# A change to a kernel

A Trainium2 kernel in raw Bass. Each change is traced through the code before it is run; then its result is given, and at the end why.

## The inputs

From the reference program:

~~~python
D_MODEL = 1024
BATCH = 1
SEQ = 128
DEPTH = 2
DEC_BATCH = 1
DEC_SEQ = 512
PAST_LEN = 128
GRID_W = 64
D_SSM = 1024
HEAD_DIM_SSM = 64
N_HEADS_SSM = D_SSM // HEAD_DIM_SSM
N_GROUPS_SSM = 4
D_STATE = 128
D_CONV = 5
SSD_CHUNK = 128
CONV_DIM = D_SSM + 2 * N_GROUPS_SSM * D_STATE
D_GMLP = 1024
N_GROUPS_GMLP = 8
GMLP_GROUP_DIM = D_GMLP // N_GROUPS_GMLP
GMLP_CHUNK = 128
IN_SIZES = (CONV_DIM, D_SSM, 2 * N_HEADS_SSM, D_GMLP, D_GMLP, D_GMLP, D_MODEL, D_MODEL)
D_IN = CONV_DIM + D_SSM + 2 * N_HEADS_SSM + 3 * D_GMLP + 2 * D_MODEL
EPS = 1e-6
kernel_name = 'hybrid_ssd_gmlp_diffusion_step'
_drawn_inputs = setup_inputs
def setup_inputs(seed: int = 0) -> dict:
    key = jax.random.key(seed)
    ks = jax.random.split(key, 24)
    nrm = jax.random.normal
    f32 = jnp.float32
    dt_lo = CONV_DIM + D_SSM
    dt_hi = dt_lo + 2 * N_HEADS_SSM
    w_in = nrm(ks[5], (DEPTH, D_MODEL, D_IN), f32) * D_MODEL ** -0.5
    w_in = w_in.at[:, :, dt_lo:dt_hi].multiply(0.1)
    dt_init = jnp.exp(jax.random.uniform(ks[8], (DEPTH, 2, N_HEADS_SSM), f32,
                                         np.log(1e-3), np.log(1e-1)))
    dt_bias = dt_init + jnp.log(-jnp.expm1(-dt_init))
    return {
        'x_prompt': nrm(ks[0], (BATCH, SEQ, D_MODEL), f32),
        'x_sample': nrm(ks[1], (DEC_BATCH, DEC_SEQ, D_MODEL), f32),
        'state_ssm': 0.5 * nrm(ks[2], (DEC_BATCH, DEPTH, 2, N_HEADS_SSM, HEAD_DIM_SSM, D_STATE), f32),
        'c': nrm(ks[3], (DEC_BATCH, D_MODEL), f32),
        'c_ctx': nrm(ks[4], (D_MODEL,), f32),
        'w_ada': nrm(ks[6], (DEPTH, D_MODEL, 3 * D_MODEL), f32) * 0.5 * D_MODEL ** -0.5,
        'b_ada': 0.01 * nrm(ks[7], (DEPTH, 3 * D_MODEL), f32),
        'norm_w': 1.0 + 0.1 * nrm(ks[9], (DEPTH, D_MODEL), f32),
        'w_in': w_in,
        'conv_w': nrm(ks[10], (DEPTH, D_CONV, CONV_DIM), f32) * D_CONV ** -0.5,
        'conv_b': 0.01 * nrm(ks[11], (DEPTH, CONV_DIM), f32),
        'dt_bias': dt_bias,
        'a_log': jnp.log(jax.random.uniform(ks[12], (DEPTH, 2, N_HEADS_SSM), f32, 1.0, 16.0)),
        'd_skip': 1.0 + 0.1 * nrm(ks[13], (DEPTH, N_HEADS_SSM), f32),
        'ssm_norm_w': 1.0 + 0.1 * nrm(ks[14], (DEPTH, D_SSM), f32),
        'w_out_m': nrm(ks[15], (DEPTH, D_SSM, D_MODEL), f32) * D_SSM ** -0.5,
        'sgu_ln_w': 1.0 + 0.1 * nrm(ks[16], (DEPTH, D_GMLP), f32),
        'sgu_ln_b': 0.1 * nrm(ks[17], (DEPTH, D_GMLP), f32),
        'w_sp': nrm(ks[18], (DEPTH, N_GROUPS_GMLP, GMLP_CHUNK, GMLP_CHUNK), f32) * GMLP_CHUNK ** -0.5,
        'b_sp': 1.0 + 0.1 * nrm(ks[19], (DEPTH, N_GROUPS_GMLP, GMLP_CHUNK), f32),
        'w_out_g': nrm(ks[20], (DEPTH, D_GMLP, D_MODEL), f32) * D_GMLP ** -0.5,
        'w_out': nrm(ks[21], (DEPTH, D_MODEL, D_MODEL), f32) * D_MODEL ** -0.5,
        'final_norm_w': 1.0 + 0.1 * nrm(ks[22], (D_MODEL,), f32),
    }
def setup_inputs(seed=0):
    import zlib
    import numpy as np
    out = dict(_drawn_inputs(seed))
    spreads = {}
    factors = {'conv_b': 2.886,
     'd_skip': 12.576,
     'sgu_ln_w': 5.518,
     'sgu_ln_b': 4.897,
     'b_sp': 5.325,
     'ssm_norm_w': 2.768}
    for name, (base, spread) in spreads.items():
        noise = np.random.default_rng([zlib.crc32(name.encode()), seed]).standard_normal(out[name].shape)
        drawn = base * np.exp(spread * noise) if base else spread * noise
        out[name] = __import__('jax').numpy.asarray(drawn.astype(out[name].dtype))
    for name, factor in factors.items():
        out[name] = (out[name] * factor).astype(out[name].dtype)
    return out
~~~

## The kernel

This version passes the check below. Parts that the changes do not touch are left out, as marked.

~~~python
from contextlib import ExitStack
import concourse.bass as bass
from concourse import mybir
P = 128
DEPTH, DM = 2, 1024
KC = DM // P
CTX, LAT = 128, 512
TOK = CTX + LAT
HALF = TOK // 2
GW, GH = 64, LAT // 64
NCH = TOK // P
NH, HD, NG = 16, 64, 4
HPG = NH // NG
GC = HPG * HD
TAPS = 5
PAD = TAPS // 2
CW = CTX + PAD + LAT
LAT0 = CTX + PAD
RAW = CW + 2 * PAD
PITCH = (RAW + 7) // 8 * 8
# ... lines 21 to 31 stand in the diff
        return 17 + V_AT.index(p)
    if p >= T_OUT or p < T_G:
# ... lines 34 to 43 left out
AXX = mybir.AxisListType.X
# ... lines 45 to 62 left out
JOBS_FIRST = [(0, q, h) for q in (1, 0) for h in (0, 1)]
NF = len(JOBS_FIRST)
JOBS_LATER = [(0, 2, 0), (0, 2, 1)] + [(1, q, h) for q in (1, 0, 2) for h in (0, 1)]
# ... lines 66 to 87 left out
class Chain:
    def __init__(self, eng, sem):
        self.eng, self.sem, self.n = eng, sem, 0
    def mark(self, ins):
        ins.then_inc(self.sem, 1)
        self.n += 1
        return self.n
    def wait(self, n=None):
        self.eng.wait_ge(self.sem, self.n if n is None else n)
    def link(self, ins):
        self.mark(ins)
        self.wait()
def build(nc, xT, wts, wada, cT, bada, normw, finalw, ssmw, convw, dtb, alog, dskip, lnw, lnb,
# ... lines 101 to 104 left out
    def region(nbytes):
        at = pos[0]
# ... lines 107 to 109 left out
    def place(name, shape, at, dt=F32):
        return nc.alloc_sbuf_tensor_at(name, shape, dt, offset=at)
    def new(name, shape, dt=F32):
        n = 4
        for s in shape[1:]:
            n *= s
        return place(name, shape, region(n), dt)
    ACTB = KC * TOK * 4
# ... lines 118 to 122 left out
    w_hi = new("w_hi", [P, 2, KC * P], F32R)
    w_lo = new("w_lo", [P, 2, KC * P], F32R)
# ... lines 125 to 130 left out
    p_lo = place("p_lo", [P, KC, TOK + 2], r_uz, F32R)
# ... lines 132 to 138 left out
    xr = place("xr", [P, KC, TOK], r_x)
# ... lines 140 to 142 left out
    p_hi = place("p_hi", [P, KC, TOK + 2], r_bc, F32R)
    r_t = region(ACTB)
    ym_hi = place("ym_hi", [P, KC, TOK], r_t, F32R)
    raw = place("raw", [P, 2, PITCH], r_t)
# ... lines 147 to 152 stand in the diff
    gm = place("gm", [P, 2, 2, P], r_t + 16384)
    yab = place("yab", [P, 2, HPG, HD], r_t + 18432)
    scan_tmp = place("scan_tmp", [P, DM], r_t + 4096)
    wsp_sb = place("wsp_sb", [P, 8, P], r_t + 8192)
# ... lines 157 to 162 left out
    c_buf = [place(f"c_buf{i}", [P, TOK], r_c + i * TOK * 4) for i in range(5)]
    xw = place("xw", [P, 2, 2, HPG, HD], r_c + 2 * TOK * 4)
    bt = place("bt", [P, 2, P], r_c + 2 * TOK * 4 + 4096)
# ... lines 166 to 172 stand in the diff
    tm = place("tm", [P, NCH, 64], r_a1)
    ex = place("ex", [P, 6, NCH, NH], r_a1 + 1280)
    ncf = place("ncf", [P, NCH, NH], r_a1 + 3200)
    ebs = place("ebs", [P, NCH, NH], r_a1 + 3520)
# ... lines 177 to 181 left out
    ident = new("ident", [P, P])
    ones = new("ones", [P, P])
    c_sb = new("c_sb", [P, KC, 2])
    sc = new("sc", [P, 2, KC, 2])
    mods = new("mods", [P, DEPTH * 3, 2, KC])
    amul = new("amul", [P, DEPTH, 2, KC])
    bada_sb = new("bada_sb", [P, DEPTH * 3, KC])
    normw_sb = new("normw_sb", [P, DEPTH, KC])
# ... lines 190 to 196 stand in the diff
    dskip_sb = new("dskip_sb", [P, DEPTH, NH])
    lnw_sb = new("lnw_sb", [P, DEPTH, KC])
    bst = new("bst", [P, NCH, 12])
    mv = new("mv", [P, NCH, 2])
    rv = new("rv", [P, NCH, 1])
    rst = new("rst", [P, 2, NCH])
    eps_sb = new("eps_sb", [P, 1])
    warm = new("warm", [P, 1])
# ... lines 205 to 210 stand in the diff
        return ctx.enter_context(nc.semaphore(name))
    w_landed = [sem("w_landed0"), sem("w_landed1")]
    w_split, tile_done, w_go = sem("w_split"), sem("tile_done"), sem("w_go")
    acc_free = [sem("acc_free0"), sem("acc_free1")]
    consts_in, consts_made, x_in = sem("consts_in"), sem("consts_made"), sem("x_in")
# ... lines 216 to 219 left out
    pre_in = [sem(f"pre_in{i}") for i in range(2 * NF)]
    row_mm, row_out, job_read = sem("row_mm"), sem("row_out"), sem("job_read")
    c_in, ct_ready, sc_ready = sem("c_in"), sem("ct_ready"), sem("sc_ready")
    sq_ready, sq_used, ssq_ready, stat_ready = sem("sq_ready"), sem("sq_used"), sem("ssq_ready"), sem("stat_ready")
    root_ready, rstd_ready, rbc_ready = sem("root_ready"), sem("rstd_ready"), sem("rbc_ready")
    hpre_ready, hhi_ready, h_ready = sem("hpre_ready"), sem("hhi_ready"), sem("h_ready")
    dte_arg, dte_ready = sem("dte_arg"), sem("dte_ready")
    dtu_ready, dtl_ready = sem("dtu_ready"), sem("dtl_ready")
    ea_ready, diag_ready, ea_mm = sem("ea_ready"), sem("diag_ready"), sem("ea_mm")
# ... lines 229 to 231 left out
    pads_ready, cv_ready, cvt_ready, conv_done = sem("pads_ready"), sem("cv_ready"), sem("cvt_ready"), sem("conv_done")
# ... lines 233 to 242 left out
    ry_ready, gt_ready, mg_ready, mhi_ready, mh_ready = sem("ry_ready"), sem("gt_ready"), sem("mg_ready"), sem("mhi_ready"), sem("mh_ready")
    amul_ready, rs_ready = sem("amul_ready"), sem("rs_ready")
# ... lines 245 to 250 stand in the diff
    def ada_first(n):
        return ada_pre[:, n, :, :] if n < 4 * NF - 1 else ada_st[:, 0, :, :]
    def acc_of(t):
        return acc[t % 2]
# ... lines 255 to 262 left out
    def evacuated(eng, t):
        eng.wait_ge(acc_free[t % 2], t // 2 + 1)
    def halves(buf):
        return buf[:, 0:TOK].rearrange("p (b n) -> p b n", b=2)
    block = ctx.enter_context(nc.Block())
    @block.sync
    def _(sp):
        def weight(t, slot):
            src = wts[t // N_TILES * N_TILES + weight_at(t % N_TILES), :, :]
            sp.dma_start(w_st[:, slot, :], src).then_inc(w_landed[slot], 16)
        def ada(n):
            if n >= 2:
                sp.wait_ge(ada_used, n - 1)
            L, q, hf = JOBS_LATER[n // 4]
            sp.dma_start(ada_st[:, n % 2, :, :], wada[L, q, hf, n % 4, :, :, :]).then_inc(ada_in[n % 2], 16)
# ... lines 278 to 291 stand in the diff
        for t in range(2, DEPTH * N_TILES):
            L, p = divmod(t, N_TILES)
            sp.wait_ge(w_split, t - 1)
            weight(t, t % 2)
            j = (p - T_G - 5) // 2
            if 0 <= j < KC and p == T_G + 2 * j + 5:
                evacuated(sp, L * N_TILES + T_G + 2 * j + 1)
                sp.dma_start(mga_dram[:, j, :], c_buf[(1, 4)[j % 2]][:, :]).then_inc(mga_out[j % 2], 16)
            if p == T_ZM + 5:
                sp.wait_ge(tile_done, L * N_TILES + T_ZM)
                for half in mga_out:
                    sp.wait_ge(half, 16 * KC // 2 * (L + 1))
                sp.dma_start(mga[:, :, :], mga_dram).then_inc(mga_in, 16)
            for i in range(len(ADA_AT[L])):
                if p == (ADA_AT[L][i - 2] + 4 if i >= 2 else T_ZM + 3):
                    if i == 0:
                        sp.wait_ge(y_ready, NU * (L + 1))
                    ada(ADA_BASE[L] + i)
        for k in range(KC):
            sp.wait_ge(fin_ready, k + 1)
            sp.dma_start(yT[:, k, :], xr[:, k, :]).then_inc(out_done, 16)
        sp.wait_ge(out_done, 16 * KC)
        sp.wait_ge(st_stored, 32 * NG * DEPTH)
        sp.wait_ge(x_stored, 16)
    @block.gpsimd
    def _(pool):
        own = Chain(pool, s_pool)
        nc.gpsimd.memset(tri[:, :, :], 1.0)
        nc.gpsimd.memset(maskb[:, :], 1.0)
        nc.gpsimd.memset(ident[:, :], 0.0)
        nc.gpsimd.memset(ones[:, :], 1.0)
        own.link(nc.gpsimd.memset(eps_sb[:, :], EPS))
        for d in range(2):
            nc.gpsimd.affine_select(out=tri[:, d, :], in_=tri[:, d, :], compare_op=ALU.is_ge, fill=0.0,
                                    base=-d, pattern=[[1, P]], channel_multiplier=-1)
        nc.gpsimd.affine_select(out=maskb[:, :], in_=maskb[:, :], compare_op=ALU.is_ge, fill=0.0,
                                base=0, pattern=[[-1, P]], channel_multiplier=1)
        nc.gpsimd.affine_select(out=ident[:, :], in_=ident[:, :], compare_op=ALU.not_equal, fill=1.0,
                                base=0, pattern=[[-1, P]], channel_multiplier=1).then_inc(consts_made, 1)
        def split(slot, landed, done):
            pool.wait_ge(w_landed[slot], landed)
            if done is not None:
                pool.wait_ge(tile_done, done)
                pool.sem_inc(w_go, 1)
            nc.gpsimd.tensor_copy(w_hi[:, slot, :], w_st[:, slot, :]).then_inc(s_pool, 1)
        def split_lo(slot, n):
            pool.wait_ge(s_pool, n)
            nc.gpsimd.tensor_tensor(w_lo[:, slot, :], w_st[:, slot, :], f(w_hi[:, slot, :]),
                                    ALU.subtract).then_inc(w_split, 1)
# ... lines 341 to 349 left out
    def _(pe):
        mm = nc.tensor.matmul
        def tile(t, hi, lo, ready=None, hooks=(), more=0):
            pe.wait_ge(w_split, t + 1)
            if t >= 2:
                pe.wait_ge(acc_free[t % 2], t // 2)
            a, s = acc_of(t), t % 2
            for k in range(KC):
                cols = slice(k * P, (k + 1) * P)
                for n, (w, x) in enumerate(((w_hi, hi), (w_lo, hi), (w_hi, lo))):
                    if ready is not None and n != 1:
                        pe.wait_ge(ready[n // 2], 8 * ready[2] + k + 1)
                    for hf in range(2):
                        n1 = HALF + hf * more
                        last = mm(a[:, hf, 0:n1], w[:, s, cols], x[:, k, hf * HALF:hf * HALF + n1],
                                  start=(k == 0 and n == 0), stop=(k == KC - 1 and n == 2))
                if k == KC - 1:
                    last.then_inc(tile_done, 1)
# ... lines 368 to 373 stand in the diff
            for v in range(2):
                for j in range(4):
# ... lines 376 to 378 left out
        def first_mm(n):
            pe.wait_ge(sc_ready, 1)
            at = 4 * n
# ... lines 382 to 399 stand in the diff
            for c in range(NCH):
                last = mm(X[0][:, c:c + 1], ssq[:, P * c:P * (c + 1)], ones[:, 0:1], start=True, stop=True)
            last.then_inc(stat_ready, 1)
# ... lines 403 to 419 left out
        def transposes(src, n):
            if n > 1:
                pe.wait_ge(tp_out, n - 1)
            for c in range(NCH):
                last = nc.tensor.transpose(xcols((X[0], X[1]), c), src(c), ident[:, :])
            last.then_inc(tp_ready, 1)
# ... lines 426 to 433 stand in the diff
                mm(X[3][:, 0:32 * DEPTH], ones[0:32, :], ea_diag[:, :, :].rearrange("p l h -> p (l h)"),
                   start=True, stop=True).then_inc(ea_mm, 1)
# ... lines 436 to 445 left out
        def a_burst(L, a):
            if a > 0:
# ... lines 448 to 454 left out
                cols = slice(0, GC) if c == 1 else slice(GC, 2 * GC) if c == NCH - 1 else slice(0, 2 * GC)
# ... lines 456 to 463 left out
        def b_burst(L, b):
            base = NU * L
            if b >= 2:
# ... lines 467 to 480 left out
                if c > 0:
                    cg = bc[:, 4 + g, off:off + P]
                    cols = slice(g * GC, (g + 1) * GC)
# ... lines 484 to 514 left out
        def y_transposes(L, j):
# ... lines 516 to 518 left out
                pe.wait_ge(y2_ready, 8 * L + j)
            for c in range(NCH):
# ... lines 521 to 536 stand in the diff
            def x_transposes(j):
# ... lines 538 to 544 stand in the diff
                                "v": lambda: v_transposes(n), "pbb": lambda: pbb_products(L),
                                "sp": lambda: spatial(L, n), "b": lambda: b_burst(L, n)}[what]()
# ... lines 547 to 568 stand in the diff
                tile(T0 + p, *h, hooks=within(p))
                tile(T0 + p + 1, yg_hi, yg_lo, ready=(yghi_ready, yg_ready, L) if j == 0 else None,
                     hooks=within(p + 1))
# ... lines 572 to 574 left out
            for j in range(8):
# ... lines 576 to 581 left out
                tile(T0 + p + 1, ym_hi, ym_lo, ready=(ymhi_ready, ym_ready, L) if j == 0 else None,
                     hooks=[(5, lambda: stat_bc(2 * L + 1))] if j == 0 else [])
            for j in range(8):
                tile(T0 + T_OUT + j, mh_hi, mh_lo, ready=(mhi_ready, mh_ready, L) if j == 0 else None,
                     hooks=[(6, lambda: stat_part(2 * L + 2))] if j == 7 else [])
# ... lines 587 to 591 left out
    def _(act):
        own = Chain(act, s_act)
        A = nc.scalar.activation
        def free(t, ins):
            ins.then_inc(acc_free[t % 2], 1)
        def pieces(a, dst_ctx, dst_lat, L, parts=P):
            n0 = (HALF - CTX) // GW
            if L % 2 == 0:
                lat = dst_lat.rearrange("p (r w) -> p r w", w=GW)
            else:
                lat = dst_lat.rearrange("p (w r) -> p r w", r=GH)
            return [(dst_ctx, a[0:parts, 0, 0:CTX]),
                    (lat[:, 0:n0, :], a[0:parts, 0, CTX:HALF].rearrange("p (r w) -> p r w", w=GW)),
                    (lat[:, n0:GH, :], a[0:parts, 1, 0:HALF].rearrange("p (r w) -> p r w", w=GW))]
        def root(n):
            if n % 2 == 1 or n == 0:
                act.wait_ge(stat_ready, n + 1)
                A(rst[:, 0, :], X[0][:, 0:NCH], ACT.Sqrt, scale=1.0 / DM, bias=eps_sb[:, 0:1]).then_inc(root_ready, 1)
            else:
                act.wait_ge(sum_ready, n // 2)
                A(rst[:, 0, :], rst[:, 0, :], ACT.Sqrt, scale=1.0 / DM, bias=eps_sb[:, 0:1]).then_inc(root_ready, 1)
# ... lines 613 to 615 left out
        def rs_copy(n):
            act.wait_ge(rbc_ready, n + 1)
            A(c_buf[4][:, CTX:TOK], X[0][:, :], ACT.Copy)
            A(c_buf[4][:, 0:CTX], X[1][:, 0:P], ACT.Copy).then_inc(rs_ready, 1)
        def warm_root():
            own.link(A(warm[:, :], eps_sb[:, :], ACT.Sqrt))
        def square(n, k, src):
# ... lines 623 to 626 left out
            A(c_buf[2 + k % 2][:, :], src, ACT.Square).then_inc(sq_ready, 1)
        def tp_copy(dst, n):
            act.wait_ge(tp_ready, n)
            A(dst[:, 1:NCH, :], X[0][:, :].rearrange("p (c n) -> p c n", n=P), ACT.Copy)
            A(dst[:, 0, :], X[1][:, 0:P], ACT.Copy).then_inc(tp_out, 1)
        act.wait_ge(c_in, 16)
        A(sc[:, 0, :, :], c_sb[:, :, :], ACT.Tanh, scale=0.5).then_inc(ct_ready, 1)
        def row_copy(n):
# ... lines 635 to 652 stand in the diff
                act.wait_ge(hpre_ready, 8 * L + k + 1)
                for v, cols in ((0, slice(0, CTX)), (1, slice(CTX, TOK))):
                    last = A(h_hi[:, k, cols], h_pre[:, k, cols], ACT.Identity, bias=mods[:, 3 * L, v, k:k + 1])
                last.then_inc(hhi_ready, 1)
            def dt_exp():
                act.wait_ge(dte_arg, L + 1)
                A(dtx[:, 0, :, :], dtx[:, 0, :, :], ACT.Exp, scale=-1.0).then_inc(dte_ready, 1)
            def dt_log():
                act.wait_ge(dtu_ready, L + 1)
                A(dtx[:, 2, :, :], dtx[:, 1, :, :], ACT.Ln).then_inc(dtl_ready, 1)
# ... lines 663 to 696 stand in the diff
                    n = NU * L + a
                    act.wait_ge(s_mm, n)
                    cols = slice(g * GC, (g + 1) * GC)
                    if c == 0:
                        if g > 0 or L > 0:
                            act.wait_ge(st_stored, 32 * (NG * L + g))
                        A(ctx_st[:, :], X[3][:, :], ACT.Copy).then_inc(s_out, 1)
# ... lines 704 to 713 left out
                if a < NU:
# ... lines 715 to 718 left out
                    A(bt[:, a % 2, :], X[2][:, 0:P], ACT.Copy).then_inc(bt_ready, 1)
# ... lines 720 to 725 left out
            def conv_tanh(i):
                n = NCONV * L + i
                act.wait_ge(cv_ready, n + 1)
                if n > 0:
                    act.wait_ge(conv_done, n)
                A(cvt[:, 0:CW], cv[:, i % 2, 0:CW], ACT.Tanh).then_inc(cvt_ready, 1)
            def copies(p):
                for k, what, n in stands(p):
                    if what == "x":
                        x_copy(n)
                    elif what == "v":
# ... lines 737 to 746 stand in the diff
                        act.wait_ge(tmT_ready, L + 1)
                    elif j == 1:
# ... lines 749 to 767 stand in the diff
                else:
                    act.wait_ge(pads_ready, L + 1)
                for dst, src in pieces(acc_of(t), *raw_row(i), L):
                    last = A(dst, src, ACT.Copy)
                free(t, last)
                if i == (4, 5)[L]:
# ... lines 774 to 778 left out
                    A(ex[:, :, :, :], ex[:, :, :, :], ACT.Exp).then_inc(ex_ready, 1)
# ... lines 780 to 784 left out
                if L > 0 and i == 2:
                    conv_tanh(1)
                    dt_log()
# ... lines 788 to 793 stand in the diff
            act.dma_start(pbb[:, :, :].rearrange("p g n -> p (g n)"), bsp[L:L + 1, :].partition_broadcast(P))\
                .then_inc(wsp_in, 16)
# ... lines 796 to 802 left out
            for what, n in order_act():
                if what == "a":
                    a_copies(n)
                elif what == "root":
                    act.wait_ge(vvar, L + 1)
                    A(rv[:, :, :], mv[:, :, 1:2], ACT.Sqrt, bias=eps_sb[:, 0:1]).then_inc(vroot, 1)
# ... lines 809 to 830 left out
                else:
# ... lines 832 to 837 left out
                    if n < NU:
# ... lines 839 to 842 left out
                        for h in range(HPG):
                            j = HPG * g + h
                            last = A(dmat[:, n % 2, h, :], cum_bc[n % 2][:, 0, h, :], ACT.Identity,
                                     bias=ncf[:, c, j:j + 1])
                            last = A(cum_bc[n % 2][:, 1, h, :], cum_bc[n % 2][:, 1, h, :], ACT.Identity,
                                     bias=ebs[:, c, j:j + 1])
# ... lines 849 to 902 left out
    def _(dve):
        own = Chain(dve, s_dve)
        TT, STT, TS = nc.vector.tensor_tensor, nc.vector.scalar_tensor_tensor, nc.vector.tensor_scalar
        def free(t, ins):
            ins.then_inc(acc_free[t % 2], 1)
        def per_head(ap, w):
            return ap.unsqueeze(2).broadcast_to([P, ap.shape[1], w])
        def ada(n):
            job, part = n // 4, n % 4
            src = ada_st[:, n % 2, :, :]
# ... lines 913 to 929 left out
        def job_out(n):
            L, q, hf = (JOBS_FIRST + JOBS_LATER)[n]
            dve.wait_ge(ada_mm, n + 1)
            cols = slice(4 * hf, 4 * hf + 4)
            total = X[2][:, 0:8].rearrange("p (v j) -> p v j", v=2)
            if n >= NF:
                total = job_sum[:, :, :]
                for v in range(2):
                    last = nc.vector.tensor_reduce(total[:, v, :], X[2 + v][:, :].rearrange("p (j n) -> p j n", n=P),
                                                   AXX, ALU.add)
                own.link(last)
            TT(mods[:, 3 * L + q, :, cols], total,
               bada_sb[:, 3 * L + q, cols].unsqueeze(1).broadcast_to([P, 2, 4]), ALU.add).then_inc(job_read, 1)
            dve.wait_ge(job_read, n + 1)
            if q == 1 and hf == 1:
                STT(out=amul[:, L, :, :], in0=mods[:, 3 * L + 1, :, :], scalar=1.0,
                    in1=normw_sb[:, L, :].unsqueeze(1).broadcast_to([P, 2, KC]),
                    op0=ALU.add, op1=ALU.mult).then_inc(amul_ready, 1)
                dve.wait_ge(amul_ready, L + 1)
        def add_square(n, k):
            dve.wait_ge(sq_ready, 8 * n + k + 1)
            src = c_buf[2 + k % 2][:, :]
# ... lines 952 to 955 left out
            else:
                ins.then_inc(ssq_ready, 1)
# ... lines 958 to 974 stand in the diff
                last = nc.vector.memset(raw[:, :, at:at + PAD], 0.0)
            last.then_inc(pads_ready, 1)
            SEG = ((0, slice(0, CTX), X[1][:, 0:CTX]), (1, slice(CTX, TOK), X[0][:, 0:LAT]))
            def h_low(k):
                dve.wait_ge(hhi_ready, 8 * L + k + 1)
                for v, cols, r in SEG:
                    last = STT(out=h_lo[:, k, cols], in0=h_pre[:, k, cols], scalar=mods[:, 3 * L, v, k:k + 1],
                               in1=f(h_hi[:, k, cols]), op0=ALU.add, op1=ALU.subtract)
                last.then_inc(h_ready, 1)
            def before(k):
                for v, cols, r in SEG:
                    last = STT(out=h_pre[:, k, cols], in0=xr[:, k, cols], scalar=amul[:, L, v, k:k + 1],
# ... lines 987 to 1012 stand in the diff
                TT(rst[:, 0, :], rst[:, 0, :], X[0][:, 8:8 + NCH], ALU.add).then_inc(sum_ready, 1)
                rstd(2 * L)
                dve.wait_ge(rbc_ready, 2 * L + 1)
# ... lines 1016 to 1028 stand in the diff
                dve.wait_ge(tmT_ready, L + 1)
                own.link(nc.vector.tensor_copy(dtv, X[2][:, 0:32 * NCH].rearrange("p (c h) -> p c h", h=32)))
                STT(out=e, in0=dtv, scalar=-1.0, in1=dtv, op0=ALU.mult, op1=ALU.max).then_inc(dte_arg, 1)
            def dt_plus():
                dve.wait_ge(dte_ready, L + 1)
                TS(u, e, 1.0, None, ALU.add).then_inc(dtu_ready, 1)
                dve.wait_ge(dtu_ready, L + 1)
                STT(out=e, in0=u, scalar=1.0, in1=e, op0=ALU.subtract, op1=ALU.subtract)
            def dt_finish():
                dve.wait_ge(dtl_ready, L + 1)
                own.link(nc.vector.reciprocal(u, u))
                own.link(TT(e, e, u, ALU.mult))
                own.link(TT(lu, lu, e, ALU.subtract))
                own.link(STT(out=tm[:, :, 0:32], in0=dtv, scalar=0.0, in1=lu, op0=ALU.max, op1=ALU.add))
                STT(out=tm[:, :, 32:64], in0=tm[:, :, 0:32], scalar=-1.0,
                    in1=ea_bc[:, L, :].unsqueeze(1).broadcast_to([P, NCH, 32]), op0=ALU.mult, op1=ALU.mult)\
                    .then_inc(tm_ready, 1)
# ... lines 1046 to 1058 left out
            def cum_rows():
                for d, sign in ((0, 1.0), (1, -1.0)):
                    rows = slice(32 * d, 32 * d + NH)
# ... lines 1062 to 1079 left out
            if L == 0:
                dve.wait_ge(ea_ready, 1)
# ... lines 1082 to 1097 stand in the diff
                r, o = raw[:, i % 2, :], cv[:, i % 2, 0:CW]
                own.link(TS(o, r[:, PAD:PAD + CW], w[:, PAD:PAD + 1], w[:, TAPS:TAPS + 1], ALU.mult, ALU.add))
                for tap in (0, 1, 3, 4):
                    ins = STT(out=o, in0=r[:, tap:tap + CW], scalar=w[:, tap:tap + 1], in1=o,
                              op0=ALU.mult, op1=ALU.add)
                    if tap < 4:
# ... lines 1104 to 1110 stand in the diff
                    dst = bc[:, i, :]
                else:
                    dst = xo[:, i % 2, 0:CW]
                    if i >= 10:
# ... lines 1115 to 1123 stand in the diff
                    cum_rows()
                if i == (5, 6)[L]:
# ... lines 1126 to 1128 left out
            def scan(n):
# ... lines 1130 to 1133 left out
                if n >= 2:
                    own.wait()
# ... lines 1136 to 1355 left out
def kernel(**inputs):
# ... lines 1357 to 1362 left out
        L, _, n = w.shape
# ... lines 1364 to 1380 left out
    xT = x.T.reshape(KC, P, TOK).transpose(1, 0, 2)
# ... lines 1382 to 1398 left out
    st = nc.dram_tensor("st", (DEPTH, 2, P, DM), F32, kind="ExternalOutput").ap()
# ... lines 1400 to 1404 left out
    new = np.asarray(r.results[0]["st"]).transpose(0, 1, 3, 2).reshape(1, DEPTH, 2, NH, HD, P)
    return (np.ascontiguousarray(y[None, :CTX]), np.ascontiguousarray(y[None, CTX:]), np.ascontiguousarray(new))
~~~

## The check

Each version is built for the chip and then run in the instruction-level simulator with its race detector on. The run must end, and the outputs must be finite and agree with the reference within bounds. A version can fail by a data race, a semaphore race, a deadlock, NaN or inf, wrong values, a read of memory that it has not written, or a refusal by the build. The simulator fills memory that was never written with NaN and refuses most reads of bytes that still belong to an earlier tile. The race detector takes semaphore waits and drains, with what follows from them, as order. Queue order serves between TensorE's matmuls and transposes, except in the row-tile case below; on another engine it does not order a compute instruction's write after an earlier compute instruction's read, whatever the distance. It also counts as data races, when nothing orders them, two engines on one PSUM bank and 32-partition quadrant, reads included; two matmuls from different row tiles of one tiling mode into one bank and quadrant; and two Pool instructions in which different Q7 cores both read or both write the same 16 partitions, the cores being counted from each operand's start partition. A wait on an engine's compute instruction covers its earlier compute instructions. Most reads of SBUF or PSUM bytes last written under another tensor's name are refused, padding included.

## Change 1, to the kernel above

~~~diff
--- before.py
+++ after.py
@@ -21,11 +21,15 @@
 NCONV = 16
 EPS = 1e-6
 N_TILES = 1 + NCONV + 8 + 16 + 8 + 32 + 8
-CONV_AT = tuple(p for p in range(1, 25) if p % 3)
+DT_AT = 1
+CONV_AT = (0, 2) + tuple(p for p in range(4, 25) if p % 3)
 V_AT = tuple(range(3, 25, 3))
 T_UZ, T_G, T_ZM, T_M, T_OUT = 25, 41, 57, 65, 81
-RAWT = 3
+RAWT, NRAW = 4, 2
+DTG = 4
 def weight_at(p):
+    if p == DT_AT:
+        return 0
     if p in CONV_AT:
         return 1 + CONV_AT.index(p)
     if p in V_AT:
@@ -147,6 +151,7 @@
     cv = place("cv", [P, 2, PITCH], r_t + 8 * PITCH)
     cvt = place("cvt", [P, PITCH], r_t + 16 * PITCH)
     xo = place("xo", [P, 2, PITCH], r_t + 20 * PITCH)
+    scp = place("scp", [P, KC, 32], r_t + 20 * PITCH)
     dmat = place("dmat", [P, 2, HPG, P], r_t)
     mmat = place("mmat", [P, 2, HPG, P], r_t + 8192)
     gdt = place("gdt", [P, 2, HPG, P], r_t + 12288)
@@ -166,7 +171,7 @@
     dtx = place("dtx", [P, 4, NCH, 32], r_c + TOK * 4)
     cum_bc = [place(f"cum_bc{i}", [P, 2, HPG, P], at) for i, at in enumerate((r_t + 4096, r_c + 2 * TOK * 4))]
     r_a0, r_a1 = region(4096), region(4096)
-    ada_row = place("ada_row", [2, 2, 512], r_a1)
+    ada_row = place("ada_row", [P, 2, 512], r_a1)
     ada_acc = [place(f"ada_acc{i}", [P, 2, 512], at) for i, at in enumerate((r_a0, r_a1))]
     st_at = [r_r + i * 4096 for i in range(5)] + [r_wp, r_wp + 4096, r_a0]
     states = [place(f"states{i}", [P, DM], at) for i, at in enumerate(st_at)]
@@ -190,7 +195,7 @@
     finalw_sb = new("finalw_sb", [P, KC])
     ssmw_sb = new("ssmw_sb", [P, DEPTH, KC])
     convw_sb = new("convw_sb", [P, DEPTH, NCONV, TAPS + 1])
-    dtb_sb = new("dtb_sb", [32, DEPTH])
+    dtb_sb = new("dtb_sb", [64, DEPTH])
     ea = new("ea", [32, DEPTH])
     ea_diag = new("ea_diag", [32, DEPTH, 32])
     ea_bc = new("ea_bc", [P, DEPTH, 32])
@@ -205,6 +210,7 @@
     job_sum = new("job_sum", [P, 2, 4])
     lnb_sb = new("lnb_sb", [P, KC])
     bsh = new("bsh", [P, RAWT, 2])
+    sel = new("sel", [P, 32])
     acc = [ctx.enter_context(nc.psum_tensor(f"acc{i}", [P, 2, 512], F32)) for i in range(2)]
     X = [ctx.enter_context(nc.psum_tensor(f"X{i}", [P, 512], F32)) for i in range(4)]
     def sem(name):
@@ -245,6 +251,7 @@
     phi_ready, plo_ready, sh_ready = sem("phi_ready"), sem("plo_ready"), sem("sh_ready")
     part_ready, part_out, sum_ready = sem("part_ready"), sem("part_out"), sem("sum_ready")
     dtrow_ready, raw_ready = sem("dtrow_ready"), sem("raw_ready")
+    sel_ready, vraw_ready, dtw_ready = sem("sel_ready"), sem("vraw_ready"), sem("dtw_ready")
     fin_ready, mga_in = sem("fin_ready"), sem("mga_in")
     mga_out = [sem("mga_out0"), sem("mga_out1")]
     s_act, s_dve, s_pool = sem("s_act"), sem("s_dve"), sem("s_pool")
@@ -278,14 +285,14 @@
         def load_consts():
             for dst, src in ((bada_sb, bada), (normw_sb, normw), (finalw_sb, finalw), (ssmw_sb, ssmw),
                              (convw_sb, convw), (dtb_sb, dtb), (ea, alog), (dskip_sb, dskip), (lnw_sb, lnw)):
-                dst = dst[:]
+                dst = dst[0:32] if dst is dtb_sb else dst[:]
                 sp.dma_start(dst, src).then_inc(consts_in, 16)
         sp.dma_start(c_sb[:, :, :], cT).then_inc(c_in, 16)
+        sp.dma_start(xr[:, :, :], xT).then_inc(x_in, 16)
         for n in range(4 * NF):
             L, q, hf = JOBS_FIRST[n // 4]
             sp.dma_start(ada_first(n), wada[L, q, hf, n % 4, :, :, :]).then_inc(pre_in[n // 2], 16)
-            if n == 7:
-                sp.dma_start(xr[:, :, :], xT).then_inc(x_in, 16)
+            if n == 3:
                 load_consts()
             if n in (11, 15):
                 weight(n // 15, n // 15)
@@ -368,6 +375,18 @@
                 for at, hook in hooks:
                     if at == k + 1:
                         hook()
+        def dt_tile(t, hi, lo, more=0):
+            pe.wait_ge(dtw_ready, t // N_TILES + 1)
+            if t >= 2:
+                pe.wait_ge(acc_free[t % 2], t // 2)
+            a, s = acc_of(t), t % 2
+            for k in range(KC):
+                for x in (hi, lo):
+                    for hf in range(2):
+                        n1 = HALF + hf * more
+                        last = mm(a[0:64, hf, 0:n1], w_hi[:, s, k * P:k * P + 64], x[:, k, hf * HALF:hf * HALF + n1],
+                                  start=(k == 0 and x is hi), stop=(k == KC - 1 and x is lo))
+            last.then_inc(tile_done, 1)
         def job_mm(n):
             pe.wait_ge(ada_used, 4 * n)
             pe.wait_ge(job_read, NF + n - 1)
@@ -382,18 +401,19 @@
             if n >= 2:
                 pe.wait_ge(row_out, n - 1)
             for k in range(KC):
-                if k % 4 == 0:
+                j = k % DTG
+                if j == 0:
                     pe.wait_ge(pre_in[(at + k // 2) // 2], 32)
-                last = mm(acc[n % 2][0:2, 0, :], sc[:, 1, k, :], ada_first(at + k // 2)[:, k % 2, :],
-                          start=(k == 0), stop=(k == KC - 1))
+                last = mm(acc[n % 2][32 * j:32 * j + 32, 0, :], scp[:, k, :], ada_first(at + k // 2)[:, k % 2, :],
+                          start=(k < DTG), stop=(k >= DTG))
             last.then_inc(row_mm, 1)
         def first_tp(n):
             pe.wait_ge(row_out, n + 1)
             if n > 0:
                 pe.wait_ge(job_read, n)
             for j in range(4):
-                last = nc.tensor.transpose(X[2][:, 0:8].rearrange("p (v j) -> p j v", v=2)[:, j, :],
-                                           ada_row[:, n % 2, P * j:P * (j + 1)], ident[0:2, 0:2])
+                last = mm(X[2][:, 0:8].rearrange("p (v j) -> p j v", v=2)[:, j, :],
+                          ada_row[:, n % 2, P * j:P * (j + 1)], sel[:, 0:2], start=True, stop=True)
             last.then_inc(ada_mm, 1)
         def stat_mm(n):
             pe.wait_ge(ssq_ready, n + 1)
@@ -426,8 +446,8 @@
         def dt_transposes(L):
             pe.wait_ge(dtrow_ready, L + 1)
             for c in range(NCH):
-                last = nc.tensor.transpose(X[2][:, 32 * c:32 * (c + 1)], c_buf[0][0:32, P * c:P * (c + 1)],
-                                           ident[0:32, 0:32])
+                last = mm(X[2][:, 32 * c:32 * (c + 1)], c_buf[0][0:64, P * c:P * (c + 1)], sel[0:64, :],
+                          start=True, stop=True)
             last.then_inc(tmT_ready, 1)
             if L == 0:
                 pe.wait_ge(diag_ready, 1)
@@ -521,16 +541,17 @@
                 last = nc.tensor.transpose(xcols((X[0], X[1]), c), x_tok[:, c, P * j:P * (j + 1)], ident[:, :])
             last.then_inc(yT_mm, 1)
         pe.wait_ge(consts_made, 1)
+        pe.wait_ge(sel_ready, 1)
         first_mm(0)
-        first_mm(1)
+        stat_mm(0)
         first_tp(0)
-        first_tp(1)
-        first_mm(2)
-        stat_mm(0)
         stat_bc(0)
-        first_mm(3)
-        first_tp(2)
-        first_tp(3)
+        for n in (1, 2):
+            first_mm(n)
+            first_tp(n)
+        def last_job():
+            first_mm(3)
+            first_tp(3)
         for L in range(DEPTH):
             T0 = L * N_TILES
             h = (h_hi, h_lo)
@@ -538,7 +559,11 @@
                 pe.wait_ge(conv_done, NCONV * L + 9 + j)
                 transposes(lambda c: xo[:, j % 2, chunk_off(c):chunk_off(c) + P], 16 * L + tp_no("x", j))
             def v_transposes(j):
-                evacuated(pe, T0 + V_AT[j])
+                if L > 0 and j == 0:
+                    pe.wait_ge(hpre_ready, 8 * (L + 1))
+                    pe.wait_ge(vraw_ready, L)
+                else:
+                    evacuated(pe, T0 + V_AT[j])
                 transposes(lambda c: c_buf[j % 2][:, P * c:P * (c + 1)], 16 * L + tp_no("v", j))
             def stand(what, n):
                 return lambda: {"a": lambda: a_burst(L, n), "x": lambda: x_transposes(n),
@@ -547,22 +572,23 @@
             def within(p):
                 return [(k, stand(what, n)) for k, what, n in stands(p)]
             if L == 0:
-                tile(T0, *h, ready=(hhi_ready, h_ready, L))
+                tile(T0, *h, ready=(hhi_ready, h_ready, L), hooks=[(4, last_job)])
             else:
                 pe.wait_ge(sh_ready, 2 * L)
                 tile(T0, p_hi, p_lo, ready=(phi_ready, plo_ready, L - 1), more=2,
                      hooks=[(4, lambda: stat_last(2 * L)), (6, lambda: stat_bc(2 * L))])
             for p in range(1, T_G):
                 hooks = within(p)
-                if p == 1:
+                if p == DT_AT + 1:
                     hooks = [((4, 6)[L], lambda: dt_transposes(L))]
-                if L > 0 and p < RAWT:
-                    tile(T0 + p, p_hi, p_lo, hooks=hooks, more=2)
-                elif L > 0 and p == RAWT:
-                    tile(T0 + p, *h, ready=(hhi_ready, h_ready, L), hooks=hooks)
+                raw_rows = L > 0 and p < RAWT
+                rows, more = ((p_hi, p_lo), 2) if raw_rows else (h, 0)
+                if p == DT_AT:
+                    dt_tile(T0 + p, *rows, more=more)
                 else:
-                    tile(T0 + p, *h, hooks=hooks)
-                if p == (2, 7)[L]:
+                    tile(T0 + p, *rows, ready=(hhi_ready, h_ready, L) if L > 0 and p == RAWT else None,
+                         hooks=hooks, more=more)
+                if p == (4, 7)[L]:
                     dt_cums2(L)
             for j in range(8):
                 p = T_G + 2 * j
@@ -635,18 +661,15 @@
             act.wait_ge(row_mm, n + 1)
             if n >= 2:
                 act.wait_ge(ada_mm, n - 1)
-            A(ada_row[:, n % 2, :], acc[n % 2][0:2, 0, :], ACT.Copy).then_inc(row_out, 1)
-        row_copy(0)
-        row_copy(1)
+            A(ada_row[:, n % 2, :], acc[n % 2][:, 0, :], ACT.Copy).then_inc(row_out, 1)
         act.wait_ge(x_in, 16)
         for k in range(KC):
             square(0, k, xr[:, k, :])
+        row_copy(0)
+        root(0)
+        row_copy(1)
         row_copy(2)
-        root(0)
-        row_copy(3)
-        act.wait_ge(consts_in, 16 * 9)
-        A(ea[:, :], ea[:, :], ACT.Exp).then_inc(ea_ready, 1)
-        act.wait_ge(job_read, NF)
+        act.wait_ge(job_read, NF - 1)
         for L in range(DEPTH):
             T0 = L * N_TILES
             def h_high(k):
@@ -663,34 +686,40 @@
             def raw_row(i):
                 r = raw[:, i % 2, :]
                 return r[:, PAD:PAD + CTX], r[:, PAD + LAT0:PAD + LAT0 + LAT]
-            dt_row = c_buf[0][0:32, 0:CTX], c_buf[0][0:32, CTX:TOK]
+            dt_row = c_buf[0][0:64, 0:CTX], c_buf[0][0:64, CTX:TOK]
+            def dt_weights():
+                t = T0 + DT_AT
+                act.wait_ge(w_split, t + 1)
+                hi, lo = (w[:, t % 2, :].rearrange("p (k n) -> p k n", n=P) for w in (w_hi, w_lo))
+                A(hi[:, :, 32:64], lo[:, :, 0:32], ACT.Copy).then_inc(dtw_ready, 1)
             if L == 0:
-                for k in range(KC):
+                for k in range(4):
                     h_high(k)
-                act.wait_ge(tile_done, T0 + 1)
-                for dst, src in pieces(acc_of(T0), *dt_row, L, 32):
-                    last = A(dst, src, ACT.Identity, bias=dtb_sb[:, L:L + 1])
-                free(T0, last)
-                act.wait_ge(acc_free[T0 % 2], T0 // 2 + 1)
-                act.sem_inc(dtrow_ready, 1)
-                dt_exp()
-                dt_log()
+                row_copy(NF - 1)
+                act.wait_ge(job_read, NF)
+                for k in range(4, KC):
+                    h_high(k)
+                A(ea[:, :], ea[:, :], ACT.Exp).then_inc(ea_ready, 1)
+                dt_weights()
             else:
+                dt_weights()
                 root(2 * L)
                 rs_copy(2 * L)
                 h_high(0)
-                evacuated(act, T0)
-                for n, (dst, src) in enumerate(pieces(halves(c_buf[2]), *dt_row, L, 32)):
-                    last = A(dst, src, ACT.Identity, bias=bsh[0:32, 0, min(n, 1):min(n, 1) + 1])
+                act.wait_ge(pads_ready, L + 1)
+                def raw_conv(i, p):
+                    evacuated(act, T0 + p)
+                    for n, (dst, src) in enumerate(pieces(halves(c_buf[3]), *raw_row(i), L)):
+                        last = A(dst, src, ACT.Identity, bias=bsh[:, p, min(n, 1):min(n, 1) + 1])
+                    last.then_inc(raw_ready, 1)
+                raw_conv(0, CONV_AT[0])
+                evacuated(act, T0 + DT_AT)
+                for n, (dst, src) in enumerate(pieces(halves(c_buf[2]), *dt_row, L, 64)):
+                    last = A(dst, src, ACT.Identity, bias=bsh[0:64, DT_AT, min(n, 1):min(n, 1) + 1])
                 last.then_inc(dtrow_ready, 1)
                 for k in range(1, KC):
                     h_high(k)
-                act.wait_ge(pads_ready, L + 1)
-                for i in range(RAWT - 1):
-                    evacuated(act, T0 + 1 + i)
-                    for n, (dst, src) in enumerate(pieces(halves(c_buf[(3, 2)[i]]), *raw_row(i), L)):
-                        last = A(dst, src, ACT.Identity, bias=bsh[:, 1 + i, min(n, 1):min(n, 1) + 1])
-                    last.then_inc(raw_ready, 1)
+                raw_conv(1, CONV_AT[1])
             def a_copies(a):
                 if a > 0:
                     c, g = A_UNITS[a - 1]
@@ -737,10 +766,19 @@
                         v_copy(n)
                     elif what == "a":
                         a_copies(n)
-            for p in range(1, T_UZ):
+            for p in range(T_UZ):
                 t = T0 + p
-                if p in V_AT or L == 0 or p >= RAWT:
+                if L == 0 or p >= RAWT:
                     act.wait_ge(tile_done, t + 1)
+                if p == DT_AT:
+                    if L == 0:
+                        act.wait_ge(consts_in, 16 * 9)
+                        for dst, src in pieces(acc_of(t), *dt_row, L, 64):
+                            last = A(dst, src, ACT.Identity, bias=dtb_sb[0:64, L:L + 1])
+                        free(t, last)
+                        evacuated(act, t)
+                        act.sem_inc(dtrow_ready, 1)
+                    continue
                 if p in V_AT:
                     j = V_AT.index(p)
                     if j == 0:
@@ -749,19 +787,25 @@
                         act.wait_ge(tm_ready, L + 1)
                     else:
                         act.wait_ge(tp_ready, 16 * L + tp_no("v", j - 2))
-                    free(t, A(halves(c_buf[j % 2]), acc_of(t)[:, :, 0:HALF], ACT.Gelu_apprx_tanh))
                     if L > 0 and j == 0:
+                        evacuated(act, t)
+                        for v, cols in ((0, slice(0, CTX)), (1, slice(CTX, TOK))):
+                            last = A(c_buf[0][:, cols], c_buf[2][:, cols], ACT.Gelu_apprx_tanh, bias=bsh[:, p, v:v + 1])
+                        last.then_inc(vraw_ready, 1)
                         copies(p + 1)
                         conv_tanh(0)
                         dt_exp()
                         continue
+                    free(t, A(halves(c_buf[j % 2]), acc_of(t)[:, :, 0:HALF], ACT.Gelu_apprx_tanh))
                     if L > 0 and j == 1:
                         conv_tanh(2)
                     conv_tanh(2 * j + 1)
+                    if j == 0:
+                        dt_log()
                     copies(p + 1)
                     continue
                 i = CONV_AT.index(p)
-                if L > 0 and i < RAWT - 1:
+                if L > 0 and i < NRAW:
                     continue
                 if i >= 2:
                     act.wait_ge(cv_ready, NCONV * L + i - 1)
@@ -788,6 +832,11 @@
                     copies(p + 1)
                     continue
                 copies(p + 1)
+                if L == 0 and i == 0:
+                    continue
+                if L == 0 and i == 1:
+                    conv_tanh(0)
+                    dt_exp()
                 if i % 2 == 0:
                     conv_tanh(i)
             act.dma_start(wsp_sb[:, :, :], wsp[L, :, :, :]).then_inc(wsp_in, 16)
@@ -958,17 +1007,21 @@
         def rstd(n):
             dve.wait_ge(root_ready, n + 1)
             nc.vector.reciprocal(rst[:, 1, :], rst[:, 0, :]).then_inc(rstd_ready, 1)
+        dve.wait_ge(consts_made, 1)
+        nc.vector.tensor_reduce(sel[:, :], ident[:, :].rearrange("p (j r) -> p r j", r=32), AXX, ALU.add)\
+            .then_inc(sel_ready, 1)
+        own.mark(nc.vector.memset(dtb_sb[32:64, :], 0.0))
+        own.mark(nc.vector.memset(scp[:, :, :], 0.0))
         dve.wait_ge(ct_ready, 1)
         own.link(STT(out=sc[:, 1, :, :], in0=sc[:, 0, :, :], scalar=1.0, in1=c_sb[:, :, :], op0=ALU.add, op1=ALU.mult))
-        TS(sc[:, 1, :, :], sc[:, 1, :, :], 0.5, None, ALU.mult).then_inc(sc_ready, 1)
-        dve.wait_ge(consts_in, 16 * 9)
-        dve.wait_ge(consts_made, 1)
-        job_out(0)
+        own.link(TS(sc[:, 1, :, :], sc[:, 1, :, :], 0.5, None, ALU.mult))
+        nc.vector.tensor_copy(scp[:, :, 0:2], sc[:, 1, :, :]).then_inc(sc_ready, 1)
         for k in range(KC):
             add_square(0, k)
+        dve.wait_ge(consts_in, 16 * 9)
+        job_out(0)
+        rstd(0)
         job_out(1)
-        own.link(TS(convw_sb[:, :, :, :], convw_sb[:, :, :, :], 0.5, None, ALU.mult))
-        rstd(0)
         for L in range(DEPTH):
             T0 = L * N_TILES
             for at in (0, PAD + CTX, RAW - PAD):
@@ -987,26 +1040,31 @@
                                in1=r, op0=ALU.mult, op1=ALU.mult)
                 last.then_inc(hpre_ready, 1)
             def unscaled(i):
-                t = T0 + i
-                rows = 32 if i == 0 else P
+                t, rows = T0 + i, 64 if i == DT_AT else P
                 dve.wait_ge(tile_done, t + 1)
                 cols = acc_of(t)[0:rows, 1, HALF:HALF + 2]
-                if i == 0:
-                    TS(bsh[0:32, 0, :], cols, dtb_sb[:, L:L + 1], None, ALU.add)
+                if i == DT_AT:
+                    TS(bsh[0:rows, i, :], cols, dtb_sb[0:rows, L:L + 1], None, ALU.add)
                 else:
                     nc.vector.tensor_copy(bsh[:, i, :], cols)
-                if i == 2:
+                if i == CONV_AT[1]:
+                    dve.wait_ge(raw_ready, NRAW * (L - 1) + 1)
+                if i == V_AT[0]:
                     dve.wait_ge(dtrow_ready, L + 1)
-                free(t, TT(halves(c_buf[(2, 3, 2)[i]])[0:rows], acc_of(t)[0:rows, :, 0:HALF],
-                           halves(c_buf[4])[0:rows], ALU.mult))
+                free(t, TT(halves(c_buf[3 - i % 2])[0:rows], acc_of(t)[0:rows, :, 0:HALF], halves(c_buf[4])[0:rows], ALU.mult))
             if L == 0:
                 dve.wait_ge(rbc_ready, 1)
-                for k in range(KC):
+                for k in range(6):
                     before(k)
                 job_out(2)
+                for k in range(4):
+                    h_low(k)
+                for k in range(6, KC):
+                    before(k)
                 job_out(3)
-                for k in range(KC):
+                for k in range(4, KC):
                     h_low(k)
+                own.link(TS(convw_sb[:, :, :, :], convw_sb[:, :, :, :], 0.5, None, ALU.mult))
             else:
                 dve.wait_ge(stat_ready, 2 * L + 1)
                 dve.wait_ge(part_out, L)
@@ -1016,13 +1074,18 @@
                 dve.wait_ge(rs_ready, L)
                 before(0)
                 unscaled(0)
-                for k in range(1, KC):
+                for k in range(1, 4):
                     before(k)
                 unscaled(1)
-                for k in range(5):
+                for k in range(4, KC):
+                    before(k)
+                for k in range(3):
                     h_low(k)
                 unscaled(2)
-                for k in range(5, KC):
+                for k in range(3, 6):
+                    h_low(k)
+                unscaled(3)
+                for k in range(6, KC):
                     h_low(k)
             e, u, lu, dtv = (dtx[:, i, :, :] for i in range(4))
             def dt_abs():
@@ -1082,16 +1145,10 @@
                 for d in range(DEPTH):
                     last = TS(ea_diag[:, d, :], ident[0:32, 0:32], ea[:, d:d + 1], None, ALU.mult)
                 last.then_inc(diag_ready, 1)
-                dve.wait_ge(ea_mm, 1)
-                own.link(nc.vector.tensor_copy(ea_bc[:, :, :], X[3][:, 0:32 * DEPTH].rearrange("p (l h) -> p l h", h=32)))
-            if L == 0:
-                dt_abs()
-                dt_plus()
-                dt_finish()
             for i in range(NCONV):
                 ch = (i + 8) % NCONV
-                if L > 0 and i < RAWT - 1:
-                    dve.wait_ge(raw_ready, (RAWT - 1) * (L - 1) + i + 1)
+                if L > 0 and i < NRAW:
+                    dve.wait_ge(raw_ready, NRAW * (L - 1) + i + 1)
                 else:
                     evacuated(dve, T0 + CONV_AT[i])
                 w = convw_sb[:, L, ch, :]
@@ -1104,7 +1161,7 @@
                         own.link(ins)
                     else:
                         ins.then_inc(cv_ready, 1)
-                if L > 0 and i == 1:
+                if i == 1:
                     dt_plus()
                 dve.wait_ge(cvt_ready, NCONV * L + i + 1)
                 if i < 8:
@@ -1115,9 +1172,13 @@
                         dve.wait_ge(tp_ready, 16 * L + tp_no("x", i - 10))
                 STT(out=dst, in0=cvt[:, 0:CW], scalar=1.0, in1=cv[:, i % 2, 0:CW],
                     op0=ALU.add, op1=ALU.mult).then_inc(conv_done, 1)
-                if L > 0 and i == 0:
+                if i == 0:
                     dt_abs()
-                if L > 0 and i == 1:
+                    if L == 0:
+                        dve.wait_ge(ea_mm, 1)
+                        own.link(nc.vector.tensor_copy(ea_bc[:, :, :],
+                                                       X[3][:, 0:32 * DEPTH].rearrange("p (l h) -> p l h", h=32)))
+                if i == 1:
                     dt_finish()
                 if i == (2, 3)[L]:
                     decay_args()
~~~

### Trace

1. Hunks in order.
- Constants: dt moves to p=1, conv tiles to 0, 2, 4, 5, ...; RAWT=4, NRAW=2, DTG=4.
- `scp` is placed at r_t+20*PITCH, over `xo`. `ada_row` becomes 128 rows, `dtb_sb` 64 rows, and `sel` is new.
- Semaphores `sel_ready`, `vraw_ready`, `dtw_ready`.
- SP: `xr` loads earlier, consts after n==3, dtb into rows 0:32.
- PE: `dt_tile`; column-tiled `first_mm`; `sel` matmuls replace two transposes; `last_job` becomes a hook in tile 0; `v_transposes(0)` gets new waits; dt_cums2 moves from p=2 to 4 for L=0.
- ACT: squares first, `dt_weights`, `raw_conv`, raw V tile.
- DVE: `sel`, memsets, `scp`, reordered jobs, `unscaled(0..3)`, moved dt steps.

2. Ada arithmetic. For n=0, j=k%4; `acc[0][32*j:32*j+32, 0, :]` starts at k=0..3 and stops at k=4..7. Each quadrant gets one start and one later add. The PSUM page limits a start's bit clear to its bank and written quadrants, so quadrant 1's start leaves quadrant 0's sum alone. K is 128 throughout, so these are column tiles, not row tiles. `scp` columns 2:32 are zero, so all 128 rows are finite and written before `row_copy`. `sel[p,r]` sums ident over j, hence 1 where p%32==r; `sel[:, 0:2]` adds the four partials. pre_in waits fall at k=0 (2n) and k=4 (2n+1), each 32, covering both block pairs.

3. Who writes the new bytes? The `scp` memset is marked, then two `own.link` waits cover it before `tensor_copy(scp[:, :, 0:2]` and `sc_ready`. `first_mm` waits `sc_ready`. `sel` reads ident after consts_made, and PE waits `sel_ready`. dtb rows 32:64 come from a DVE memset, rows 0:32 from DMA. ACT waits consts_in 144 and job_read 4, a later DVE instruction, so both writes are ordered. `A(ea...)` lost its direct consts_in wait; job_read 4 follows DVE's own consts_in wait, which carries it.

4. Start-up order: can it lock? ACT squares wait only x_in (and left-out sq_used waits); DVE sends sc_ready first, then adds squares. PE: first_mm(0), stat_mm(0), first_tp(0) needing row_out 1. ACT: row_copy(0), then root(0) needing stat_ready 1. DVE: job_out(0) needing ada_mm 1, then rstd(0), which frees stat_bc(0). For n=1,2 the chain row_mm → row_out → ada_mm → job_read runs forward; first_tp(2) wants job_read 2, which job_out(1) gives.

5. The hook. Tile 0 runs k=0..3 and needs hhi 4 and h_ready 4. ACT gives h_high 0..3 after job_read 3; jobs 2 and 3 are q=0 halves 0 and 1, so `mods` for k<4 exist. DVE runs before(0..5), job_out(2), h_low(0..3). PE then does first_mm(3) into acc[1], which row_copy(1) has released (row_out≥2). ACT row_copy(3), PE first_tp(3) and DVE job_out(3) complete, and k=4..7 follow. Tile 0 accumulates in acc[0], free since first_tp(2) waited row_out 3; tile 1 uses acc[1], read before row_out 4. No cycle.

6. before(k) now writes h_pre while first_mm(2) may read, and h_hi/h_lo k<4 are written before blocks 12..14 are read. The places of ada_pre, h_pre, h_hi and h_lo are left out. The printed code cannot show an overlap; this stays an open risk, not a finding.

7. `scp` lifetime: bytes 12960..13984 of r_t. raw ends at 5184, cv at 10368, cvt at 12960. The next visible user is `xo` from conv i=8, long after first_mm(3), through conv and tile waits. Ordered.

8. dt arithmetic. `dt_weights` waits w_split t+1, then copies w_lo columns 0:32 into w_hi 32:64. `dt_tile` streams hi and lo: rows 0:32 are w_hi(h_hi+h_lo), rows 32:64 are w_lo(h_hi+h_lo). The `sel[0:64, :]` matmul adds row r to r+32, and the bias there is zero. Pool's refill of this slot waits on the tile being done, and PE waited dtw_ready, so the ACT read and write precede it. ACT reading and writing these operands in SBUF is legal by engine.

9. L=0 dt chain. ACT p=0 copies raw 0; p=1 writes c_buf[0][0:64], frees, increments dtrow_ready 1. PE transposes in tile 2 at k=3 (hook 4), then waits diag_ready, which DVE sends before the conv loop. DVE conv 0 waits cvt_ready 1; ACT gives it at p=2 (i=1), then dt_exp waits dte_arg from DVE dt_abs after conv 0. DVE i=1: cv_ready 2, dt_plus, wait cvt_ready 2. ACT p=3: tmT, gelu, conv_tanh(1), dt_log. DVE dt_finish follows. p=6 waits tm_ready, reachable. dt_cums2 after tile 4 follows tile 3, on which dt_log depends; its own waits are left out. ea_bc is copied after ea_mm, before dt_finish.

10. L=1, T0=89. ACT first waits w_split 91; Pool's split of tile 90 needs only tile 88 done, not tile 89, whose stat_bc hook needs ACT's later root. DVE: before(0), unscaled(0) → c_buf[3]; unscaled(1) → c_buf[2]; unscaled(2) → c_buf[3] after raw_ready 1; unscaled(3) → c_buf[2] after dtrow_ready 2. Each overwrite waits for its reader. ACT raw_conv(0), dt row, h_high 1..7, raw_conv(1) gives raw_ready 2. h_low(0..2), then (3..5), never pass h_high. acc_free gets one increment per tile: unscaled frees 89..92, and ACT skips them.

11. p_hi shares r_bc with `bc`. RAWT=4 makes tile 92 read p_hi too. Conv 0 writes bc[:,0], but unscaled(3) waits tile_done 93 first, so all four readers are finished.

12. Raw V tile. ACT waits tmT_ready 2 (PE has read c_buf[0]) and evacuated(92), applies bias `bsh[:, p, v:v + 1]` with p=3, inside the new size 4. PE v_transposes(0) waits vraw_ready 1 and hpre_ready 16, so X[0] and X[1] are no longer read by `before`. Conv waits: raw_ready 1 for i=0, 2 for i=1, matching. Then conv_tanh(0), dt_exp, and at i=2 conv_tanh(1), dt_log, in the order DVE asks.

13. Was the c_buf[3] write by unscaled(0) ordered after the last square's read? DVE waits stat_ready 3 before, which PE raises with the last of its matmuls that read c_buf[3]. Ordered. Space: bsh and sel add about 136 bytes; the total cannot be formed.

14. Weighing. Every printed chain closes on order, values and first writers. The riskiest new accesses are the early h writes ahead of first_mm(3), whose places are unseen; among printed ones it is the p_hi read by the fourth raw tile, closed by `dve.wait_ge(tile_done, t + 1)`. The forecast is a pass, with a data race over ada_pre as the leading alternative.

Verdict before the run: it passes the check (chance of passing: 69 in 100).

### Result

The version passed the check.

## Why change 1 passed

A near version failed with a data race:

~~~text
RaceCondition: Serialization hazard (Pool instruction with Q7 core 2 writing SBUF partitions 32-47 then Pool instruction with Q7 core 0 writing SBUF partitions 32-47): the earlier instruction is Pool instruction #8 and engine Pool is only synchronized with Pool instructions through #4 when the current instruction issues; two Q7 cores both reading, or both writing, the same 16 SBUF partitions at the same time can corrupt data and hang the Pool engine (seen on trn2 hardware). Make the Pool engine wait for the earlier instruction's completion before it issues the current one.
Earlier instruction:
[cut]
~~~

From that version to this one:

~~~diff
--- before.py
+++ after.py
@@ -328,5 +328,4 @@
         nc.gpsimd.memset(ident[:, :], 0.0)
         nc.gpsimd.memset(ones[:, :], 1.0)
-        nc.gpsimd.memset(dtb_sb[32:64, :], 0.0)
         own.link(nc.gpsimd.memset(eps_sb[:, :], EPS))
         for d in range(2):
@@ -1012,4 +1011,5 @@
         nc.vector.tensor_reduce(sel[:, :], ident[:, :].rearrange("p (j r) -> p r j", r=32), AXX, ALU.add)\
             .then_inc(sel_ready, 1)
+        own.mark(nc.vector.memset(dtb_sb[32:64, :], 0.0))
         own.mark(nc.vector.memset(scp[:, :, :], 0.0))
         dve.wait_ge(ct_ready, 1)
~~~

The padding rows of `dtb_sb` were the delicate spot. The tensor grew to `[64, DEPTH]`, the DMA fills only `dst[0:32]`, and `dtb_sb[0:64, L:L + 1]` is used as a bias, so rows 32 to 63 need a zero from some engine. This version writes it on DVE: `own.mark(nc.vector.memset(dtb_sb[32:64, :], 0.0))`. Two later `own.link` calls wait on that chain before `sc_ready`, and ACT's use comes after `job_read` reaches 4, a later DVE instruction.

The near version issued the same memset on Pool, between `nc.gpsimd.memset(ones[:, :], 1.0)` and the `eps_sb` memset, with no wait between them. The settled rule is that Pool cores are counted from the operand's start partition. A memset starting at partition 32 therefore uses core 0 on partitions 32-47, while one starting at partition 0 uses core 2 there. The message reports exactly this: core 2 writing 32-47, then core 0 writing 32-47, with Pool synchronized only through #4. The earlier instruction, #8, is likely the `ones` memset; its text is cut. Different addresses do not excuse it, since the rule concerns the 16 partitions. The remaining printed Pool memsets take whole tensors from partition 0, so each core stays on its own partitions.

On a chip. No chip run of this version is shown, and a pass in the simulator leaves that open.

The trace in hindsight. The forecast was right. Step 3 came nearest: "dtb rows 32:64 come from a DVE memset, rows 0:32 from DMA", with the order to ACT traced through `job_read`. It did not ask why the engine matters, so the Pool core hazard that the near version met was never weighed, and step 14 named the `p_hi` read as the riskiest printed access instead. Step 2's "ident over j, hence 1 where p%32==r" and its quadrant argument hold on recount. Step 6 rested on left-out placements; the pass settles for the simulator that no race was reported between the early h writes and the ada blocks. Step 9 also left dt_cums2's waits unseen, and the run ended.

To carry over. When a memset of a partition range not starting at 0 is added, check which engine issues it: on Pool, a neighbour that starts at another partition and writes the same partitions puts two Q7 cores on the same 16 partitions, a hazard unless a wait or an explicit drain separates them.
